# A change to a kernel

A Trainium2 kernel in raw Bass. Each change is traced through the code before it is run; then its result is given, and at the end why.

## The inputs

From the reference program:

~~~python
D_MODEL = 1024
BATCH = 1
SEQ = 256
DEPTH = 4
GRID_W = 64
CTX_LEN = 256
N_MIXERS = 3
EPS = 1e-6
NEG_INF = -1e30
ROPE_BASE = 10000.0
ADA_STD = 0.02
A_HEADS = 16
A_KV_HEADS = 4
A_HEAD_DIM = 64
A_WINDOW = 128
A_BLOCK = 128
A_WIDTH = A_HEADS * A_HEAD_DIM
A_KV_WIDTH = A_KV_HEADS * A_HEAD_DIM
A_IN = 2 * A_WIDTH + 2 * A_KV_WIDTH
B_HEADS = 8
B_NOPE = 128
B_ROPE = 64
B_VDIM = 128
B_Q_RANK = 256
B_KV_RANK = 128
B_BLOCK = 128
B_WIDTH = B_HEADS * B_VDIM
B_IN = B_Q_RANK + B_KV_RANK + B_ROPE + B_WIDTH
C_HEADS = 4
C_QK_DIM = 128
C_V_DIM = 256
C_QK_WIDTH = C_HEADS * C_QK_DIM
C_WIDTH = C_HEADS * C_V_DIM
C_CONV = 5
C_CHUNK = 128
C_IN = 2 * C_QK_WIDTH + 3 * C_WIDTH + 4 * C_HEADS
F_BIAS = 3.0
DEPTH_2 = 1
HEAD_DIM = 64
NSA_HEADS = 8
NSA_KV_GROUPS = 2
SWA_HEADS = 8
SWA_KV_GROUPS = 2
FOX_HEADS = 8
MIX_WIDTH = 8 * HEAD_DIM
N_BRANCH = 3
Q_BLOCK = 128
CMP_LEN = 32
CMP_STRIDE = 16
CMP_HIDDEN = 256
SLC_LEN = 64
SLC_TOPK = 8
NSA_WINDOW = 256
SWA_WINDOW = 128
def setup_inputs(seed=0):
    out = dict(first_inputs(seed))
    for name, value in second_inputs(seed + 1).items():
        if name != "x":
            out[name + "_2"] = value
    return out
def setup_inputs(seed=0):
    import zlib
    import numpy as np
    out = dict(_drawn_inputs(seed))
    spreads = {}
    factors = {'l0_sink': 8.0,
     'l1_g_qa': 3.462,
     'l3_sink': 8.0,
     'norm_mix_2': 3.319,
     'qk_gain_2': 5.247,
     'cmp_pos_2': 4.487,
     'sinks_2': 22.164,
     'conv_b_2': 6.197,
     'norm_ffn_2': 4.503}
    for name, (base, spread) in spreads.items():
        noise = np.random.default_rng([zlib.crc32(name.encode()), seed]).standard_normal(out[name].shape)
        drawn = base * np.exp(spread * noise) if base else spread * noise
        out[name] = jnp.asarray(drawn.astype(out[name].dtype))
    for name, factor in factors.items():
        out[name] = (out[name] * factor).astype(out[name].dtype)
    return out
~~~

## The kernel

This version passes the check below. Parts that the changes do not touch are left out, as marked.

~~~python
from contextlib import ExitStack
import numpy as np
import concourse.bass as bass
from concourse import mybir
F32 = mybir.dt.float32
ALU = mybir.AluOpType
ACT = mybir.ActivationFunctionType
AX_X = mybir.AxisListType.X
P = 128
D = 1024
DC = D // P
SEQ = 256
LT = SEQ // P
TILES = 2 * LT
HALF = 512
STRIP = 32
BLOCK = DC * HALF
RING = 3
# ... lines 19 to 23 left out
PADS = 6
# ... lines 25 to 29 left out
B_HEADS, B_NOPE, B_ROPE, B_V = 8, 128, 64, 128
B_QR, B_KVR = 256, 128
C_HEADS, C_QK, C_V, C_TAPS = 4, 128, 256, 5
HEADS2, DIM2 = 8, 64
# ... lines 34 to 39 stand in the diff
SC_PARTS = 8
HEADS_TURNED = (12, 14, 18)
P_ORDER = [(0, 0), (1, 0), (0, 1), (1, 1)] + [(b, t) for b in range(2, 7) for t in range(2)]
EARLY = 4
START_BANKS = [0, 1] + [4, 5, 6, 7, 2, 3, 0, 1]
TURNED_EARLY = 6
SWAPS = 4
# ... lines 47 to 49 left out
KINDS = ("window", "latent", "mlstm", "window")
NEXT = (1, 2, 3, "s")
MODULATION_STEPS = [("ada", _i, 8, 3 * _i) for _i in range(4)] + [("turn", 0, 0, 11)]
BESIDE = {0: [("z", 1, 4, 0), ("z", 2, 4, 2), ("z", 3, 4, 4), ("ada", 0, 8, 6), ("ada", 1, 8, 9), ("z", 4, 4, 10),
              ("z", 5, 4, 14), ("z", 6, 4, 16), ("ada", 2, 8, 18), ("z", 7, 4, 19), ("ada", 3, 8, 22), ("turn", 0, 0, 24)],
          1: MODULATION_STEPS, 2: MODULATION_STEPS, 3: [("z", _i, 4, 2 * _i - 2) for _i in range(1, 8)]}
# ... lines 56 to 59 left out
def weight_blocks():
    blocks = []
    blocks += [(f"0 ada {i}", BLOCK) for i in range(EARLY)]
    for layer, kind in enumerate(KINDS):
        if kind == "window":
            names = ("q0", "ada 4", "q1", "ada 5", "kv", "z0") if layer == 0 else ("q0", "q1", "kv", "z0")
            blocks += [(f"{layer} {n}", BLOCK) for n in names]
            blocks += [(f"{layer + (what == 'ada')} {what}{'' if what == 'z' else ' '}{i}", BLOCK) for what, i in BESIDE_BLOCKS[layer]]
        elif kind == "latent":
            blocks += [(f"{layer} down", BLOCK), (f"{layer} z0", BLOCK), (f"{layer} z1", BLOCK),
                       (f"{layer} uq", 2 * B_HEADS * (B_NOPE + B_ROPE)),
                       (f"{layer} ukv", B_HEADS * (B_NOPE + B_V))]
        else:
            blocks += [(f"{layer} v0", BLOCK), (f"{layer} gates", DC * 16)]
            blocks += [(f"{layer} {n}", BLOCK) for n in ("qk0", "qk1", "v1", "o0", "o1", "z0", "z1")]
        if kind != "window":
            blocks += [(f"{layer + 1} ada {i}", BLOCK) for i in range(EARLY)]
        if layer + 1 < len(KINDS):
            blocks += [(f"{layer} out0", BLOCK), (f"{layer + 1} ada 4", BLOCK), (f"{layer} out1", BLOCK), (f"{layer + 1} ada 5", BLOCK)]
        else:
            blocks += [(f"{layer} out0", BLOCK), (f"{layer} out1", BLOCK)]
    blocks += [(f"s p{i}", BLOCK) for i in range(6)] + [("s small", DC * 32), ("s p6", BLOCK)]
    blocks += [("s m0", BLOCK), ("s cmp_k", BLOCK), ("s cmp_v", BLOCK), ("s m1", BLOCK), ("s cmp_w2", 4 * DIM2)]
# ... lines 83 to 89 stand in the diff
WINDOW_QKV = {3: [("q", _c) for _c in range(8)] + [("k", 0), ("k", 1)] + [("v", _t) for _t in range(4)]}
WINDOW_QKV[0] = WINDOW_QKV[3][8:]
LATENT_Q = [entry for _c in range(4) for entry in (("rope", _c), ("nope", 2 * _c), ("nope", 2 * _c + 1))]
QK_TURNS = [(4, 5), (6, 7), (18,), (8, 9), (10, 11), (12, 13), (14, 15), (0, 1), (2, 3), (16, 17)]
# ... lines 94 to 123 left out
        last = layer == len(KINDS) - 1
# ... lines 125 to 173 left out
STAGES = {}
# ... lines 175 to 185 left out
BANK_OF, BEFORE, _holder, _last = [], [], {}, -1
# ... lines 187 to 197 left out
    elif _g in BESIDE_GROUPS:
# ... lines 199 to 204 left out
V_UPTO = [0]
# ... lines 206 to 225 left out
def build(nc, dram, out):
    with ExitStack() as ctx:
# ... lines 228 to 230 left out
        def flag(name):
            if name not in sems:
                sems[name] = ctx.enter_context(nc.semaphore(name.replace(" ", "_")))
            return sems[name]
        ring = sbuf("ring", [P, RING, BLOCK])
# ... lines 236 to 260 left out
        X, XN, HT, QT, KT, V, Z, R = (region(i) for i in range(8))
# ... lines 262 to 269 left out
        down = V[:, 0:4 * 384].rearrange("p (t n) -> p t n", t=TILES)
# ... lines 271 to 286 left out
        near = XN.rearrange("p (u n) -> p u n", n=P)
        decay_rows = [[probs[:, 0, 0:HALF], probs[:, 1, 0:HALF]], [probs[:, 2, 0:HALF], probs_t[:, 0, :]], [HT[:, 0:HALF], HT[:, HALF:2 * HALF]]]
        decay_turned = HT[:, 2 * HALF:4 * HALF].rearrange("p (s n) -> p s n", s=2)
        oT = feats(R)
        neg_top, floor = logf, gsum
        gate_logits, small_logits = probs_t[0:16, 1, :], probs_t[:, 1, 0:SEQ]
        hT2 = HT[:, 0:2048].rearrange("p (c t) -> p c t", c=DC)
        qk = region(3, 2)[:, 0:2 * 2432].rearrange("p (t n) -> p t n", t=LT)
        vv = KT[:, 768:768 + 2 * 1184].rearrange("p (t n) -> p t n", t=LT)
        qkT = region(5, 2)[:, 0:19 * SEQ].rearrange("p (c t) -> p c t", c=19)
        squares = [(X[:, 2048:4096], XN[:, 3200:3584]), (HT[:, 2048:4096], XN[:, 3584:3968])]
        branch_rows = Z[:, 768:768 + 2 * PAIRS * 260].rearrange("p (s n) -> p s n", s=2 * PAIRS)
        branch_turned = Z[:, 2328:2328 + PAIRS * HALF].rearrange("p (s n) -> p s n", s=PAIRS)
        o2T = QT[:, 0:3072].rearrange("p (c t) -> p c t", c=12)
        bias = R.rearrange("p (h j) -> p h j", h=16)
        rev_hot = XN[0:BUCKETS, 2048:2432]
        rev_mask = XN[0:16, 2432:2816]
        rev = XN[0:16, 2816:3200]
        merge = [[arena[:, 4096 * m + 2048 + D * t:4096 * m + 2048 + D * (t + 1)] for t in range(LT)]
                 for m in range(3)]
        merged = XN[:, 0:2048].rearrange("p (t n) -> p t n", t=LT)
        mergedT = hT2
        act = region(3, 2)[:, 0:FFC * SEQ].rearrange("p (c t) -> p c t", c=FFC)
# ... lines 310 to 315 stand in the diff
        hid = KT[:, 3136:3136 + 512].rearrange("p (w n) -> p w n", w=2)
        hidT = KT[:, 3648:3648 + 120].rearrange("p (w k n) -> p w k n", w=2, k=2)
        kc = KT[0:30, 3768:3832]
        vc = KT[0:N_CMP, 3832:3960].rearrange("p (g d) -> p g d", g=2)
        kcT = KT[:, 3960:3975]
# ... lines 321 to 325 left out
        negc_rows = [XN[64 * e:64 * e + 8, 0:2048].rearrange("p (r t) -> p r t", r=8) for e in range(2)]
        negcT = [probs_t[64 * e:64 * e + 8, 0, 0:SEQ] for e in range(2)]
        cst = lambda i: consts[:, P * i:P * (i + 1)]
        ident, turn, ones, upto, since = (cst(i) for i in range(5))
        cos, sin = consts[:, 6 * P:6 * P + SEQ], consts[:, 6 * P + SEQ:]
        vcol = lambda name: vec[:, VECTORS[name][0]:VECTORS[name][0] + VECTORS[name][1]]
# ... lines 332 to 338 stand in the diff
        far_scratch = nc.dram_tensor("far_scratch", (8, 8), F32, kind="Internal").ap()
        parts_made, parts_v, parts_a, sums_made = flag("parts_made"), flag("parts_v"), flag("parts_a"), flag("sums_made")
        made, saved_v, saved_a = flag("made"), flag("saved_by_vector"), flag("saved_by_scalar")
        weights_in = [flag(f"weights_in_{i}") for i in range(RING)]
# ... lines 343 to 355 left out
        def wait_saved(eng, stage, upto_group=None):
            groups = groups_of(stage)
            by_v, by_a = saved_counts(groups[-1 if upto_group is None else upto_group - 1] + 1)
# ... lines 359 to 364 left out
        def rows(t):
            return slice(t * P, (t + 1) * P)
        attention = {}
        window, first_pair, n_pairs = {}, {}, 0
        for layer in (0, 3):
            pairs = []
# ... lines 371 to 382 left out
        for t in range(TILES):
            lat = t < LT
            keys = slice(0, 2 * SEQ) if lat else slice(SEQ, 2 * SEQ)
            for h in range(B_HEADS):
                at, cols = slice(64 * (h % 2), 64 * (h % 2) + 64), slice(B_V * h, B_V * (h + 1))
# ... lines 388 to 395 left out
        for kind in ("sliding", "forget", "selected"):
            for t in (1, 0):
                n = P * (t + 1)
                for q in range(2):
                    for part in ("selected", "window") if kind == "selected" else (kind,):
                        i = ("selected", "window", "sliding", "forget").index(part)
                        values = []
                        for j in range(2):
# ... lines 404 to 409 left out
                            branch_pairs.append(dict(
                                part=part, t=t, n=n, heads=heads, queries=qc, keys=kc_at,
# ... lines 412 to 415 left out
                        branch_quads.append(dict(
                            part=part, t=t, first=part != "window", last=part != "selected",
# ... lines 418 to 498 left out
        def beside(layer):
            products, turns, tanhs, z_saves, ada_saves = {}, {}, {}, {}, {}
            for what, i, per_step, start in BESIDE[layer]:
# ... lines 502 to 509 left out
                elif i == EARLY - 1:
# ... lines 511 to 528 left out
                                   vcol(gain)[:, 4 * (i % 2) + j:4 * (i % 2) + j + 1], None) for j in range(4)]
        def turned_qk(i, ps):
            gain_of = lambda c: half_gain[:, 8 + c // 4:9 + c // 4] if c < 12 else \
                vcol("gain")[:, (5 if c < 16 else 1 if c < 18 else 3):][:, 0:1]
# ... lines 533 to 538 stand in the diff
        def _(pe):
            mm = nc.tensor.matmul
            def begin(g):
                assert g == groups_begun[0], (g, groups_begun, GROUP_STAGE[g])
                groups_begun[0] += 1
                return free_bank(g)
            def free_bank(g):
# ... lines 546 to 551 left out
                return bank[BANK_OF[g]]
            def weights(name):
                i = BLOCK_AT[name]
                pe.wait_ge(weights_in[i % RING], 16 * (i // RING + 1))
                return ring[:, i % RING, :]
            def project(g, pairs, out=None, stop_inc=True):
                ps = begin(g)
                dst = ps[0:pairs[0][0].shape[1], 0:pairs[0][1].shape[1]]
                for k, (a, b) in enumerate(pairs):
                    last = mm(dst, a, b, start=(k == 0), stop=(k == len(pairs) - 1))
# ... lines 562 to 585 left out
            def modulation_products(layer, i, done=True):
                which, blocks = modulation_of(i)
# ... lines 588 to 593 left out
                for k in range(DC):
                    if (layer, i) == (0, 0) and k % (DC // 2) == 0:
                        pe.wait_ge(flag("first_half_in") if k == 0 else weights_in[0], 16)
# ... lines 597 to 607 left out
            def modulation_turn(layer, which):
                g, n = modulation_group(layer, "turn" if which == "early" else "late turn"), 2 * EARLY if which == "early" else 4
                pe.wait_ge(saved_v, V_UPTO[modulation_group(layer, which) + 1])
# ... lines 611 to 671 left out
            def cumulated():
# ... lines 673 to 676 left out
                mm(ps[:, 8:16], upto, logf[:, 1, :], start=False, stop=True).then_inc(made, 1)
# ... lines 678 to 727 left out
            def branch_products(i):
                m, half, t = branch_of[i]
                pe.wait_ge(b_saved, 8 * (BRANCH_ORDER.index(m) + 1))
# ... lines 731 to 872 left out
            def attend_window(layer):
                pairs, p0 = window[layer], first_pair[layer]
# ... lines 875 to 892 left out
                def outputs(k):
# ... lines 894 to 898 left out
                    dst = o_bank[(k0 + k) % 2]
# ... lines 900 to 967 left out
            def seven_products(layer, b, between=None):
                at, g = FIRST_QUAD[layer] + b, STAGES[f"{layer} quads"][b]
                w = weights(f"{layer} {QUADS[layer][b]}").rearrange("p (k n) -> p k n", k=DC)
                t1, t2, t4 = weight_sums[layer][b]
                s1, s2, s3, s4 = token_sums[layer]
                by_feature = QUADS[layer][b][0] == "q"
                def product(i, tokens, columns):
                    for j in range(2):
                        for k in range(4):
                            if at == 0 and i < 2 and j == 0:
                                wait_saved(pe, "0 hT", 4 * i + k + 1)
                            left, right = (columns, tokens) if by_feature else (tokens, columns)
# ... lines 980 to 984 left out
                product(0, part_of(hT, 0, 0), part_of(w, 0, 0)).then_inc(parts_made, 1)
                product(1, part_of(hT, 0, 1), part_of(w, 0, 1)).then_inc(parts_made, 1)
# ... lines 987 to 993 left out
                product(2, s2, t2).then_inc(parts_made, 1)
                if b:
                    pe.wait_ge(saved_v, V_UPTO[STAGES[f"{layer} quads"][b - 1] + 1])
                product(3, s1, t1).then_inc(parts_made, 1)
                pe.wait_ge(parts_a, at + 1)
                pe.wait_ge(sums_made, 4 * at + 3)
                product(4, s3, part_of(w, 1, 0)).then_inc(parts_made, 1)
                pe.wait_ge(parts_v, 6 * at + 1)
                product(5, s4, part_of(w, 1, 1)).then_inc(parts_made, 1)
# ... lines 1003 to 1005 left out
                product(6, part_of(hT, 1, 1), t4).then_inc(made, 1)
                weights_done()
            def output_projection(layer, tiles):
                groups, src = y_groups(layer), oT if KINDS[layer] == "mlstm" else qT
# ... lines 1010 to 1052 left out
            for layer, kind in enumerate(KINDS):
# ... lines 1054 to 1086 left out
                elif kind == "latent":
# ... lines 1088 to 1110 left out
                    groups = list(groups_of(f"{layer} v"))
# ... lines 1112 to 1118 left out
                else:
# ... lines 1120 to 1131 left out
                    pe.wait_ge(saved_v, V_UPTO[g + 1])
# ... lines 1133 to 1142 left out
                    groups = list(groups_of(f"{layer} z"))
# ... lines 1144 to 1157 left out
            groups = groups_of("s p")
            for at, (i, t) in enumerate(P_ORDER):
# ... lines 1160 to 1166 left out
                if (i, t) == (6, 0):
                    wait_saved(pe, "s p", 12)
                    pe.wait_ge(saved_v, V_UPTO[STAGES["s small logits"][0] + 1])
# ... lines 1170 to 1195 left out
            groups = groups_of("s out")
            for t in range(LT):
                wait_tile("s yT", t)
                for half in range(2):
                    token_major([groups[2 * t + half]], f"s out{half}", mergedT, [t])
# ... lines 1201 to 1207 left out
            def gated_products(f, ps, cols, parts=range(2)):
                w = weights(f"s ff{f // 2}")
                for part in parts:
                    for k in range(DC):
                        a = k * HALF + SEQ * part + P * (f % 2)
                        last = mm(ps[:, SEQ * part + cols.start:SEQ * part + cols.stop], w[:, a:a + P], hT2[:, k, cols],
                                  start=(k == 0), stop=(k == DC - 1))
                return last
            groups = groups_of("s ff")
            wait_tile("s h2T", 0)
            gated_products(0, free_bank(groups[0]), rows(0))
            gated_products(1, free_bank(groups[1]), rows(0), (0,))
            turn_tile("s h2T", 1, 4 * 4 + LT)
            gated_products(1, bank[BANK_OF[groups[1]]], rows(0), (1,))
            wait_tile("s h2T", 1)
            for f, g in enumerate(groups):
# ... lines 1224 to 1247 stand in the diff
            steps = flag("vector_step")
            taken = [0]
            def step(ins):
                taken[0] += 1
                return ins.then_inc(steps, 1)
            def settle():
                dve.wait_ge(steps, taken[0])
            def wait_made(g):
                dve.wait_ge(made, g + 1)
                return bank[BANK_OF[g]]
            def save(stage, outputs, part=None):
                for i, g in enumerate(groups_of(stage)):
                    if not owner(g, "v") or (part is not None and i not in part):
                        continue
                    ps = wait_made(g)
                    for dst, src, by, plus in outputs(i, ps):
                        if by is None:
                            last = vec_op.tensor_copy(dst, src)
                        elif plus is None:
                            last = vec_op.tensor_scalar(dst, src, by, None, ALU.mult)
                        else:
                            last = vec_op.tensor_scalar(dst, src, by, plus, ALU.mult, ALU.add)
# ... lines 1270 to 1281 left out
            def beside_step(layer, i):
                z_saves, ada_saves = beside(layer)[3:5]
                if i in z_saves:
                    gate_feature_values(layer, LT if layer == 3 else TILES, z_saves[i])
                    dve.wait_ge(saved_v, V_UPTO[z_group(layer, z_saves[i]) + 1])
                if i in ada_saves:
                    save_modulation(layer + 1, ada_saves[i])
            def scale_columns(layer):
                dve.wait_ge(saved_v, V_UPTO[modulation_group(layer, "turn") + 1])
# ... lines 1291 to 1294 left out
            def scale_gates(layer):
                dve.wait_ge(saved_v, V_UPTO[modulation_group(layer, "late turn") + 1])
# ... lines 1297 to 1321 left out
            def rotate(a, b):
                for i in range(a, b):
                    dst, other = swaps[i][2], swapped[:, i % SWAPS, :]
# ... lines 1325 to 1328 left out
                    vec_op.tensor_tensor(dst, dst, other, ALU.add).then_inc(flag("rotated"), 1)
# ... lines 1330 to 1340 left out
            def attend_window(layer):
                pairs, p0 = window[layer], first_pair[layer]
# ... lines 1343 to 1420 left out
            def save_cumulated_turn():
# ... lines 1422 to 1425 left out
                dve.wait_ge(saved_v, V_UPTO[g + 1])
# ... lines 1427 to 1450 left out
            def compressed_maxima():
                dve.wait_ge(saved_v, V_UPTO[STAGES["s sc"][0] + 1])
# ... lines 1453 to 1458 left out
                for t in (1, 0):
                    vec_op.tensor_tensor(cscore[:, t], cscore[:, t], cstat[:, t, 0, :].unsqueeze(2).broadcast_to([P, HEADS2, N_CMP]),
                                         ALU.subtract).then_inc(flag("cshift_ready"), 1)
# ... lines 1462 to 1480 left out
            def save_branch(i):
                (m, half, t), g = branch_of[i], STAGES["s branch"][i]
                cols = slice(HALF * half, HALF * (half + 1))
# ... lines 1484 to 1486 left out
                dst = merged[:, t, cols] if m == BRANCH_ORDER[0] else branch_tmp
                vec_op.scalar_tensor_tensor(dst, merge[m][t][:, cols], 1.0, ps[:, :], ALU.add, ALU.mult).then_inc(saved_v, 1)
                if m != BRANCH_ORDER[0]:
                    dve.wait_ge(saved_v, V_UPTO[g + 1])
# ... lines 1491 to 1556 left out
            def finish_log_forget(rows_of, target, value):
                dve.wait_ge(flag("softplus"), value)
                dve.wait_ge(flag("forget_ready"), value)
                vec_op.tensor_tensor(target, target, rows_of, ALU.subtract).then_inc(flag("logf_ready"), 1)
            def add_tokens(layer):
                wait_saved(dve, f"{layer} hT")
                s1, s2, s3, s4 = token_sums[layer]
# ... lines 1564 to 1568 left out
                vec_op.tensor_tensor(s4, part_of(hT, 0, 1), s2, ALU.subtract).then_inc(flag("token_sums_ready"), 1)
            def combine(layer, b, between):
# ... lines 1571 to 1573 left out
                def add(dst, i, term, have):
                    dve.wait_ge(parts_v, 6 * at + have)
                    return vec_op.scalar_tensor_tensor(dst, pair_of(part_bank(layer, b, i)[:, :]), scale, term, ALU.mult, ALU.add)
                if b:
                    dve.wait_ge(saved_v, V_UPTO[STAGES[f"{layer} quads"][b - 1] + 1])
# ... lines 1579 to 1598 left out
            def mlstm(layer):
# ... lines 1600 to 1605 left out
                dve.wait_ge(saved_v, V_UPTO[g + 1])
# ... lines 1607 to 1611 left out
                vec_op.memset(Z[:, 0:PADS * 520], 0.0).then_inc(flag("pad_cleared"), 1)
# ... lines 1613 to 1615 left out
                def convolve(c, taps):
                    w = lambda j: vcol("conv")[:, C_TAPS * c + j:C_TAPS * c + j + 1]
                    pad, dst = qk_pad[:, c % PADS], qT[:, c, :].rearrange("p (s t) -> p s t", s=2)
                    for j in taps:
                        if j == 0:
                            dve.wait_ge(parts_v, 6 * (FIRST_QUAD[layer] + c // 4) + 6)
                            dve.wait_ge(saved_v, V_UPTO[STAGES[f"{layer} quads"][c // 4] + 1])
# ... lines 1623 to 1672 left out
                dve.wait_ge(saved_v, V_UPTO[g + 1])
# ... lines 1674 to 1707 left out
                def products(i):
# ... lines 1709 to 1711 left out
                    for d in range(2):
                        row, cols = decay_rows[i % 3][d], q["used"][d]
# ... lines 1714 to 1725 left out
                def both_directions(i):
                    q, s = decay[i], 2 * i % SLOTS
                    d = 1 - q["base"]
                    base, other, cols = decay_rows[i % 3][q["base"]], decay_rows[i % 3][d], q["used"][d]
# ... lines 1730 to 1732 left out
                def save_output(i):
                    q = decay[i]
                    cols = slice(C_V * q["h"], C_V * (q["h"] + 1))
# ... lines 1736 to 1738 left out
                def normalise_head(j):
                    t, h = j // C_HEADS, j % C_HEADS
                    dve.wait_ge(flag("roots_done"), root_at[f"{layer} head {j}"])
                    cols = slice(C_V * h, C_V * (h + 1))
                    vec_op.scalar_tensor_tensor(o[:, t, cols], o[:, t, cols], rstd[:, 16 + 4 * t + h:17 + 4 * t + h],
                                                z[:, t, cols], ALU.mult, ALU.mult).then_inc(flag("heads_normed"), 1)
# ... lines 1745 to 1766 left out
            def residual(layer, tiles):
                groups = y_groups(layer)
                def gated(i):
                    half, t = i // tiles, i % tiles
                    ps = wait_made(groups[i])
                    dve.wait_ge(flag("y_squared"), y_before[layer] + i + 1)
                    cols = slice(HALF * half, HALF * (half + 1))
                    vec_op.tensor_tensor(y[:, t, cols], ps[:, :], gate_rows[:, t // LT, cols], ALU.mult).then_inc(saved_v, 1)
# ... lines 1775 to 1779 left out
                for t in range(tiles):
# ... lines 1781 to 1784 left out
                    dve.wait_ge(saved_v, V_UPTO[groups[tiles + t] + 1])
# ... lines 1786 to 1806 left out
            for layer, kind in enumerate(KINDS):
# ... lines 1808 to 1849 left out
                elif kind == "latent":
# ... lines 1851 to 1853 left out
                    wait_saved(dve, f"{layer} down")
# ... lines 1855 to 1858 left out
                    def open_gate(b, i):
                        k = 4 * b + i
                        dst = quad_target(layer, b, *((0, 0), (1, 1), (0, 1), (1, 0))[i])
                        dve.wait_ge(flag("z_tanh"), z_before[layer] + k + 1)
                        dve.wait_ge(parts_v, 6 * (FIRST_QUAD[layer] + b) + min(6, (1, 5, 6, 7)[i]))
                        if i == 3:
                            dve.wait_ge(saved_v, V_UPTO[STAGES[f"{layer} quads"][b] + 1])
# ... lines 1866 to 1920 left out
            dve.wait_ge(saved_v, V_UPTO[STAGES["s small"][0] + 1])
# ... lines 1922 to 1948 left out
            for i, g in enumerate(groups_of("s out")):
                t, half = i // 2, i % 2
                cols = slice(HALF * half, HALF * (half + 1))
                ps = wait_made(g)
                vec_op.tensor_tensor(x[:, t, cols], x[:, t, cols], ps[:, :], ALU.add).then_inc(saved_v, 1)
# ... lines 1954 to 1961 left out
            for f, g in enumerate(groups_of("s ff")):
                ps = wait_made(g)
                w = lambda j: vcol("ff_conv")[:, 3 * f + j:3 * f + j + 1]
                dst = ff_pre[:, f % 2, :]
                step(vec_op.tensor_scalar(dst, ps[:, 0:SEQ], w(2), vcol("ff_bias")[:, f:f + 1], ALU.mult, ALU.add))
                settle()
                step(vec_op.scalar_tensor_tensor(dst[:, 1:SEQ], ps[:, 0:SEQ - 1], w(1), dst[:, 1:SEQ], ALU.mult, ALU.add))
                settle()
                vec_op.scalar_tensor_tensor(dst[:, 2:SEQ], ps[:, 0:SEQ - 2], w(0), dst[:, 2:SEQ], ALU.mult, ALU.add)\
# ... lines 1971 to 1981 stand in the diff
            def wait_made(g):
                sc.wait_ge(made, g + 1)
                return bank[BANK_OF[g]]
            def save(stage, outputs, part=None):
                for i, g in enumerate(groups_of(stage)):
                    if not owner(g, "a") or (part is not None and i not in part):
                        continue
                    ps = wait_made(g)
                    for dst, src, by, plus in outputs(i, ps):
                        if by is None:
                            last = act_op(dst, src, ACT.Copy)
                        else:
                            last = act_op(dst, src, ACT.Identity, bias=0.0 if plus is None else plus, scale=by)
# ... lines 1995 to 2023 left out
            def attend_window(layer):
                pairs, p0 = window[layer], first_pair[layer]
# ... lines 2026 to 2069 left out
            def attend_branches():
# ... lines 2071 to 2078 left out
                def save_turned(i):
# ... lines 2080 to 2083 left out
                    act_op(branch_turned[:, i % PAIRS, 0:w], turned_bank[i % 2][:, 0:w], ACT.Copy).then_inc(b_tsaved, 1)
# ... lines 2085 to 2100 left out
            def save_hidden(w):
                ps = wait_made(STAGES["s hid"][w])
                act_op(hid[:, w, :], ps[:, 0:CMP_HID], ACT.Copy).then_inc(saved_a, 1)
# ... lines 2104 to 2140 left out
            def save_first_part(layer, b):
                at = FIRST_QUAD[layer] + b
                sc.wait_ge(parts_made, 6 * at + 1)
                act_op(first_part, part_bank(layer, b, 0)[:, :], ACT.Copy, scale=QUAD_SCALE[layer]).then_inc(parts_a, 1)
            def mlstm(layer):
# ... lines 2146 to 2150 left out
                def save_v(t):
                    ps = wait_made(groups_of(f"{layer} v")[t])
                    act_op(v[:, t, 0:HALF], ps[:, :], ACT.Copy).then_inc(saved_a, 1)
# ... lines 2154 to 2191 left out
                def save_turned(i):
# ... lines 2193 to 2196 left out
                    act_op(decay_turned[:, i % 2, 0:w], turned_bank[i % 2][:, 0:w], ACT.Copy).then_inc(d_tsaved, 1)
# ... lines 2198 to 2241 left out
            for layer, kind in enumerate(KINDS):
# ... lines 2243 to 2263 left out
                elif kind == "latent":
                    for t, g in enumerate(groups_of(f"{layer} down")):
# ... lines 2266 to 2270 left out
                        act_op(down[:, t, :], ps[:, 0:384], ACT.Copy).then_inc(saved_a, 1)
# ... lines 2272 to 2306 left out
            for k in range(2):
                act_op(shifted[0:64, 1, k, :], ps[64 * k:64 * k + 64, 0:SEQ], ACT.Copy)
                last = act_op(shifted[64:128, 1, k, 0:SEQ - 1], ps[64 * k:64 * k + 64, 1:SEQ], ACT.Copy)
# ... lines 2310 to 2319 left out
            for t in range(LT):
                sc.wait_ge(saved_v, V_UPTO[STAGES["s out"][2 * t + 1] + 1])
                square_x(t)
                if t == 0:
                    save("s h2T", turned_pair("norm_ffn"), range(0, 2))
            save("s h2T", turned_pair("norm_ffn"), range(2, 4))
            for f in range(FFC):
                sc.wait_ge(flag("ff_pre_ready"), f + 1)
# ... lines 2328 to 2333 stand in the diff
            taken = [0]
            def step(ins):
                taken[0] += 1
                ins.then_inc(steps, 1)
                pool.wait_ge(steps, taken[0])
# ... lines 2339 to 2354 left out
            def weight_differences(layer, b):
                at, block = FIRST_QUAD[layer] + b, BLOCK_AT[f"{layer} {QUADS[layer][b]}"]
                w = ring[:, block % RING, :].rearrange("p (k n) -> p k n", k=DC)
                t1, t2, t4 = weight_sums[layer][b]
                pool.wait_ge(weights_in[block % RING], 16 * (block // RING + 1))
                if b:
                    pool.wait_ge(parts_made, 6 * at - 2)
                nc.gpsimd.tensor_tensor(t1, part_of(w, 1, 0), part_of(w, 0, 0), ALU.subtract).then_inc(sums_made, 1)
                pool.wait_ge(sums_made, 4 * at + 1)
                nc.gpsimd.tensor_tensor(t2, part_of(w, 1, 1), t1, ALU.subtract).then_inc(sums_made, 1)
                nc.gpsimd.tensor_tensor(part_of(w, 1, 0), part_of(w, 1, 1), part_of(w, 1, 0), ALU.subtract).then_inc(sums_made, 1)
            def last_difference(layer, b):
                at, block = FIRST_QUAD[layer] + b, BLOCK_AT[f"{layer} {QUADS[layer][b]}"]
                w = ring[:, block % RING, :].rearrange("p (k n) -> p k n", k=DC)
                t1, t2, t4 = weight_sums[layer][b]
# ... lines 2370 to 2372 left out
                nc.gpsimd.tensor_tensor(t4, part_of(w, 0, 1), t2, ALU.subtract).then_inc(sums_made, 1)
# ... lines 2374 to 2382 left out
            def gates_out(layer):
                pool.wait_ge(saved_v, V_UPTO[STAGES[f"{layer} gate"][0] + 1])
# ... lines 2385 to 2465 left out
            pool.wait_ge(saved_v, V_UPTO[STAGES["s rev"][0] + 1])
# ... lines 2467 to 2472 left out
            for i, q in enumerate(branch_pairs):
# ... lines 2474 to 2477 left out
                for e in range(2):
                    row, s = branch_rows[:, 2 * (i % PAIRS) + e, 0:q["n"]], 2 * i % SLOTS + e
                    if q["gates"][e] is None:
                        nc.gpsimd.tensor_scalar(row, row, stat[:, 3, s:s + 1], None, ALU.mult).then_inc(b_norm, 1)
                    else:
# ... lines 2483 to 2488 stand in the diff
            for i, (_, used) in enumerate(BLOCKS):
                if i >= RING:
                    if i - RING < len(block_free_at):
                        used_by, value = block_free_at[i - RING]
                        sp.wait_ge(used_by, value)
                    else:
                        sp.wait_ge(flag("down_used"), i - RING - len(block_free_at) + 1)
                if i == 0:
                    sp.dma_start(ring[:, 0, 0:used // 2], dram["stream"][0, :, 0:used // 2]).then_inc(flag("first_half_in"), 16)
                a = 0 if i else used // 2
                sp.dma_start(ring[:, i % RING, a:used], dram["stream"][i, :, a:used])\
                  .then_inc(weights_in[i % RING], 16)
                if i == 0:
                    sp.dma_start(consts[:, :], dram["consts"]).then_inc(flag("constants_in"), 16)
                    sp.dma_start(vec[:, :], dram["vectors"]).then_inc(flag("constants_in"), 16)
                if i == 0:
                    sp.dma_start(x[:, 0:LT, :], dram["x"].rearrange("(t p) d -> p t d", p=P)).then_inc(flag("x_in"), 16)
                    sp.dma_start(x[:, LT:TILES, :], dram["ctx"].rearrange("(t p) d -> p t d", p=P)).then_inc(flag("x_in"), 16)
# ... lines 2507 to 2517 stand in the diff
def spread(v):
    return np.broadcast_to(np.asarray(v).reshape(1, -1), (P, np.asarray(v).size))
def block_of(w):
    k, n = w.shape
    return w.reshape(k // P, P, n).transpose(1, 0, 2).reshape(P, -1)
def lay_out_weights(w):
    out = {}
    for layer, kind in enumerate(KINDS):
# ... lines 2526 to 2531 left out
        if kind == "window":
            q = w_in[:, :1024].reshape(D, A_HEADS, A_DIM)[:, Q_ORDER, :].reshape(D, 1024)
# ... lines 2534 to 2536 left out
        elif kind == "latent":
            kpe = w_in[:, 384:448]
            out[f"{layer} down"] = block_of(np.concatenate([w_in[:, :384], kpe, kpe], axis=1))
# ... lines 2540 to 2551 left out
    at, cols = 0, {}
# ... lines 2553 to 2555 left out
        cols[n] = w_in[:, at:at + k]
# ... lines 2557 to 2571 left out
    gate, up, down = (np.asarray(w[n])[0] for n in ("w_gate_2", "w_up_2", "w_down_2"))
    for i in range(FFC // 2):
        at = slice(2 * P * i, 2 * P * (i + 1))
# ... lines 2575 to 2661 left out
~~~

## The check

Each version is built for the chip and then run in the instruction-level simulator with its race detector on. The run must end, and the outputs must be finite and agree with the reference within bounds. A version can fail by a data race, a semaphore race, a deadlock, NaN or inf, wrong values, a read of memory that it has not written, or a refusal by the build. The simulator fills memory that was never written with NaN and refuses most reads of bytes that still belong to an earlier tile.

## Change 1, to the kernel above

~~~diff
--- before.py
+++ after.py
@@ -34,6 +34,9 @@
 N_CMP, CMP_LEN, CMP_STRIDE, CMP_HID = 15, 32, 16, 256
 FF = 2816
 FFC = FF // P
+DOWN_BLOCKS = (FFC + 3) // 4
+DOWN_PAIRS = [list(range(2 * _i, min(2 * _i + 2, FFC // 2))) for _i in range(DOWN_BLOCKS)]
+DOWN_ORDER, LAST_ORDER = (0, 1, 5, 2, 3, 4, 6), (0, 1, 2, 3, 5, 4, 6)
 BUCKETS = 32
 BRANCH_ORDER = (1, 2, 0)
 BEFORE_BRANCHES = 5
@@ -83,7 +86,7 @@
     blocks += [(f"s m{i}", BLOCK) for i in range(2, 6)]
     blocks += [(f"s branch{i}", BLOCK) for i in BRANCH_ORDER] + [("s out0", BLOCK), ("s out1", BLOCK)]
     blocks += [(f"s ff{i}", BLOCK) for i in range(FFC // 2)]
-    blocks += [(f"s down{i}", D * min(4, FFC - 4 * i)) for i in range((FFC + 3) // 4)]
+    blocks += [(f"s down{i}", D * min(4, FFC - 4 * i)) for i in range(DOWN_BLOCKS)]
     return blocks
 BLOCKS = weight_blocks()
 BLOCK_AT = {name: i for i, (name, _) in enumerate(BLOCKS)}
@@ -310,6 +313,11 @@
         ff_pre = V[:, 0:2 * SEQ].rearrange("p (b t) -> p b t", b=2)
         ff_act = V[:, 512:512 + 2 * SEQ].rearrange("p (b t) -> p b t", b=2)
         branch_tmp = V[:, 1024:1024 + HALF]
+        act_parts = act[:, :, :].rearrange("p (a k) (t n) -> p a k t n", k=2, t=2)
+        act_sums = [r.rearrange("p (a n) -> p a n", n=P) for r in
+                    (XN[:, 0:1408], XN[:, 1408:2816], KT[:, 1536:2944], HT[:, 2048:3456])]
+        down_sums = [[r[:, 1024 * i:1024 * (i + 1)].rearrange("p (a n) -> p a n", n=HALF) for i in range(3)] for r in (Z, R)]
+        down_first, down_total, down_other = (V[:, 1536 + HALF * i:1536 + HALF * (i + 1)] for i in range(3))
         spare = gate_rows.rearrange("p r d -> p (r d)")
         shifted = spare[:, 0:1024].rearrange("p (w g t) -> p w g t", w=2, g=2)
         windows = spare[:, 1024:2048].rearrange("p (w c s) -> p w c s", w=2, c=16)
@@ -332,7 +340,8 @@
         bank = [ctx.enter_context(nc.psum_tensor(f"bank{i}", [P, HALF], F32)) for i in range(8)]
         score_bank, turned_bank = [bank[4], bank[5]], [bank[3], bank[6]]
         o_bank = [bank[2], bank[7]]
-        ff_banks = [bank[4], bank[5], bank[6], bank[7]]
+        ff_banks = [bank[i] for i in (4, 5, 7, BANK_OF[STAGES["s ff"][FFC - 4]], BANK_OF[STAGES["s ff"][FFC - 3]], 6,
+                                      BANK_OF[STAGES["s ff"][FFC - 2]])]
         scratch = nc.dram_tensor("rev_scratch", (P, 16, 384), F32, kind="Internal").ap()
         g_scratch = nc.dram_tensor("g_scratch", (8, HALF), F32, kind="Internal").ap()
         gate_scratch = nc.dram_tensor("gate_scratch", (2, DC, P), F32, kind="Internal").ap()
@@ -533,6 +542,9 @@
             return [(qkT[:, c, :], ps[:, SEQ * j:SEQ * (j + 1)], gain_of(c), None) for j, c in enumerate(QK_TURNS[i])]
         def turned_merged(i, ps):
             return [(mergedT[:, 4 * (i % 2):4 * (i % 2) + 4, rows(i // 2)], ps[:, :].rearrange("p (c t) -> p c t", c=4), 0.5, None)]
+        def down_block(i):
+            n = len(DOWN_PAIRS[i])
+            return ring[:, BLOCK_AT[f"s down{i}"] % RING, 0:2 * D * n].rearrange("p (a k h n) -> p a k h n", a=n, k=2, h=2)
         block = ctx.enter_context(nc.Block())
         block_free_at, groups_begun, modulations = [], [0], []
         @block.tensor
@@ -1224,24 +1236,43 @@
                 gated_products(f, begin(g), rows(1) if f < 2 else slice(0, SEQ)).then_inc(made, 1)
                 if f % 2:
                     weights_done()
-            late = FFC - FFC % 4
-            for f in range(late):
-                w = weights(f"s down{f // 4}")
-                pe.wait_ge(saved_v, V_UPTO[groups[f] + 1])
-                for t in range(LT):
-                    for half in range(2):
-                        a = D * (f % 4) + HALF * half
-                        last = mm(ff_banks[2 * t + half][:, :], act[:, f, rows(t)], w[:, a:a + HALF], start=(f == 0), stop=False)
-                if f % 4 == 3:
-                    last.then_inc(flag("down_used"), 1)
-            w = weights(f"s down{late // 4}")
-            for t in range(LT):
-                for half in range(2):
-                    for f in range(late, FFC):
-                        pe.wait_ge(saved_v, V_UPTO[groups[f] + 1])
-                        a = D * (f % 4) + HALF * half
-                        last = mm(ff_banks[2 * t + half][:, :], act[:, f, rows(t)], w[:, a:a + HALF], start=False, stop=(f == FFC - 1))
-                    last.then_inc(flag("sum_made"), 1)
+            def down_products(i, product, pairs):
+                w = down_block(i)
+                s1, s2, s3, s4 = act_sums
+                t1, t2, t4 = down_sums[i % 2]
+                for a in pairs:
+                    b = a - DOWN_PAIRS[i][0]
+                    left, right = ((act_parts[:, a, 0, 0, :], w[:, b, 0, 0, :]), (act_parts[:, a, 1, 0, :], w[:, b, 1, 0, :]),
+                                   (s2[:, a, :], t2[:, b, :]), (s1[:, a, :], t1[:, b, :]), (s3[:, a, :], w[:, b, 0, 1, :]),
+                                   (s4[:, a, :], w[:, b, 1, 1, :]), (act_parts[:, a, 1, 1, :], t4[:, b, :]))[product]
+                    last = mm(ff_banks[product][:, :], left, right, start=(a == 0), stop=(a == FFC // 2 - 1))
+                return last
+            def down_ready(i, product):
+                if product == 2:
+                    pe.wait_ge(flag("down_sums"), 3 * i + 2)
+                elif product == 3:
+                    pe.wait_ge(saved_v, V_UPTO[groups[FFC - 2] + 1])
+                    pe.wait_ge(flag("down_sums"), 3 * i + 1)
+                elif product == 4:
+                    pe.wait_ge(flag("down_differences"), i + 1)
+                elif product == 6:
+                    pe.wait_ge(flag("down_sums"), 3 * i + 3)
+                if 2 <= product <= 5:
+                    pe.wait_ge(flag("act_sums"), i + 1)
+            for i in range(DOWN_BLOCKS - 2):
+                weights(f"s down{i}")
+                pe.wait_ge(saved_v, V_UPTO[groups[4 * i + 3] + 1])
+                for product in DOWN_ORDER:
+                    down_ready(i, product)
+                    last = down_products(i, product, DOWN_PAIRS[i])
+                last.then_inc(flag("down_used"), 1)
+            pe.wait_ge(saved_v, V_UPTO[groups[FFC - 1] + 1])
+            for product in LAST_ORDER:
+                for i in range(DOWN_BLOCKS - 2, DOWN_BLOCKS):
+                    weights(f"s down{i}")
+                    down_ready(i, product)
+                    last = down_products(i, product, DOWN_PAIRS[i])
+                last.then_inc(flag("sum_made"), 1)
         @block.vector
         def _(dve):
             vec_op = nc.vector
@@ -1971,11 +2002,50 @@
                     .then_inc(flag("ff_pre_ready"), 1)
                 dve.wait_ge(flag("ff_gelu"), f + 1)
                 vec_op.tensor_tensor(act[:, f, :], ps[:, SEQ:2 * SEQ], ff_act[:, f % 2, :], ALU.mult).then_inc(saved_v, 1)
-            for t in range(LT):
-                for half in range(2):
-                    cols = slice(HALF * half, HALF * (half + 1))
-                    dve.wait_ge(flag("sum_made"), 2 * t + half + 1)
-                    vec_op.tensor_tensor(x[:, t, cols], x[:, t, cols], ff_banks[2 * t + half][:, :], ALU.add).then_inc(flag("out_ready"), 1)
+            for i in range(DOWN_BLOCKS):
+                n, w = len(DOWN_PAIRS[i]), down_block(i)
+                t1, t2, t4 = (r[:, 0:n, :] for r in down_sums[i % 2])
+                at = BLOCK_AT[f"s down{i}"]
+                dve.wait_ge(weights_in[at % RING], 16 * (at // RING + 1))
+                if i >= 2:
+                    dve.wait_ge(flag("down_used"), i - 1)
+                vec_op.tensor_tensor(t1, w[:, :, 0, 1, :], w[:, :, 0, 0, :], ALU.subtract).then_inc(flag("down_sums"), 1)
+                dve.wait_ge(flag("down_sums"), 3 * i + 1)
+                vec_op.tensor_tensor(t2, w[:, :, 1, 1, :], t1, ALU.subtract).then_inc(flag("down_sums"), 1)
+                dve.wait_ge(flag("down_sums"), 3 * i + 2)
+                vec_op.tensor_tensor(t4, w[:, :, 1, 0, :], t2, ALU.subtract).then_inc(flag("down_sums"), 1)
+            out_of = lambda t, half: x[:, t, HALF * half:HALF * (half + 1)]
+            def add_part(dst, i, term):
+                return vec_op.tensor_tensor(dst, term, ff_banks[i][:, :], ALU.add)
+            def add(dst, term):
+                return vec_op.tensor_tensor(dst, dst, term, ALU.add)
+            def part_made(i):
+                dve.wait_ge(flag("sum_made"), LAST_ORDER.index(i) + 1)
+            part_made(0)
+            step(add_part(out_of(0, 0), 0, out_of(0, 0)))
+            settle()
+            part_made(1)
+            add_part(out_of(0, 0), 1, out_of(0, 0)).then_inc(flag("out_ready"), 1)
+            part_made(2)
+            dve.wait_ge(flag("first_down_saved"), 1)
+            step(add_part(down_total, 2, down_first))
+            settle()
+            step(add(out_of(0, 1), down_total))
+            part_made(3)
+            settle()
+            step(add_part(out_of(0, 1), 3, out_of(0, 1)))
+            step(add_part(out_of(1, 1), 3, out_of(1, 1)))
+            settle()
+            part_made(5)
+            add_part(out_of(0, 1), 5, out_of(0, 1)).then_inc(flag("out_ready"), 1)
+            part_made(4)
+            step(add_part(down_other, 4, down_total))
+            settle()
+            add(out_of(1, 1), down_other).then_inc(flag("out_ready"), 1)
+            step(add(out_of(1, 0), down_other))
+            settle()
+            part_made(6)
+            add_part(out_of(1, 0), 6, out_of(1, 0)).then_inc(flag("out_ready"), 1)
         @block.scalar
         def _(sc):
             act_op = nc.scalar.activation
@@ -2328,6 +2398,8 @@
                 if f >= 2:
                     sc.wait_ge(saved_v, V_UPTO[STAGES["s ff"][f - 2] + 1])
                 act_op(ff_act[:, f % 2, :], ff_pre[:, f % 2, :], ACT.Gelu_apprx_tanh).then_inc(flag("ff_gelu"), 1)
+            sc.wait_ge(flag("sum_made"), 1)
+            act_op(down_first, ff_banks[0][:, :], ACT.Copy).then_inc(flag("first_down_saved"), 1)
         @block.gpsimd
         def _(pool):
             steps = flag("gpsimd_step")
@@ -2483,6 +2555,24 @@
                         nc.gpsimd.tensor_scalar(row, row, stat[:, 3, s:s + 1], q["gates"][e], ALU.mult, ALU.mult).then_inc(b_norm, 1)
             for t in range(LT):
                 root_of_x(f"s ffn {t}")
+            def add_acts(i):
+                a, b = DOWN_PAIRS[i][0], DOWN_PAIRS[i][-1] + 1
+                s1, s2, s3, s4 = (r[:, a:b, :] for r in act_sums)
+                part = lambda k, t: act_parts[:, a:b, k, t, :]
+                pool.wait_ge(saved_v, V_UPTO[STAGES["s ff"][2 * b - 1] + 1])
+                nc.gpsimd.tensor_tensor(s3, part(0, 0), part(0, 1), ALU.subtract)
+                step(nc.gpsimd.tensor_tensor(s1, part(0, 1), part(1, 1), ALU.add))
+                step(nc.gpsimd.tensor_tensor(s2, s1, part(0, 0), ALU.subtract))
+                nc.gpsimd.tensor_tensor(s4, part(1, 0), s2, ALU.subtract).then_inc(flag("act_sums"), 1)
+            def subtract_down(i):
+                at, w = BLOCK_AT[f"s down{i}"], down_block(i)
+                pool.wait_ge(weights_in[at % RING], 16 * (at // RING + 1))
+                pool.wait_ge(flag("down_sums"), 3 * i + 1)
+                nc.gpsimd.tensor_tensor(w[:, :, 0, 1, :], w[:, :, 1, 1, :], w[:, :, 0, 1, :], ALU.subtract).then_inc(flag("down_differences"), 1)
+            for i in range(DOWN_BLOCKS):
+                add_acts(i)
+            for i in range(DOWN_BLOCKS):
+                subtract_down(i)
         @block.sync
         def _(sp):
             sp.dma_start(cond[:, :, :], dram["cond"]).then_inc(flag("cond_in"), 16)
@@ -2507,11 +2597,10 @@
                 if i == BLOCK_AT["0 q0"]:
                     sp.dma_start(masks[:, :, :].rearrange("p s k -> p (s k)"), dram["masks"][0]).then_inc(flag("first_masks_in"), 16)
                     sp.dma_start(table[:, :], dram["table"]).then_inc(flag("table_in"), 16)
-            for t in range(LT):
-                for half in range(2):
-                    cols = slice(HALF * half, HALF * (half + 1))
-                    sp.wait_ge(flag("out_ready"), 2 * t + half + 1)
-                    sp.dma_start(out[0, rows(t), cols], x[:, t, cols]).then_inc(flag("out_written"), 16)
+            for i, (t, half) in enumerate(((0, 0), (0, 1), (1, 1), (1, 0))):
+                cols = slice(HALF * half, HALF * (half + 1))
+                sp.wait_ge(flag("out_ready"), i + 1)
+                sp.dma_start(out[0, rows(t), cols], x[:, t, cols]).then_inc(flag("out_written"), 16)
             sp.wait_ge(flag("out_written"), 16 * 2 * LT)
 def columns_of(v):
     return np.asarray(v).reshape(-1, P).T
~~~

### Trace

1. The hunks, in order.
- Constants: `DOWN_BLOCKS` = (22+3)//4 = 6. `DOWN_PAIRS` = [0,1],[2,3],[4,5],[6,7],[8,9],[10]. Two product orders are added.
- Block list: same count, new name for the bound.
- New SBUF views: `act_parts`; `act_sums` in XN, XN, KT, HT; `down_sums` in Z and R; `down_first/total/other` in V[1536:3072].
- `ff_banks`: seven banks, namely 4, 5, 7, bank of ff group 18, bank of group 19, 6, bank of group 20.
- `down_block`: ring slot viewed as [a, k, h, 512].
- PE: seven products per pair. Waits on `down_sums`, `down_differences`, `act_sums`, `saved_v`; increments `down_used` and `sum_made`.
- Vector: three weight differences per block, then the combination into `x`, with `out_ready`.
- Scalar: copy of `ff_banks[0]`, with `first_down_saved`.
- GpSimd: `add_acts`, then in-place `subtract_down`.
- Sync: output order (0,0),(0,1),(1,1),(1,0).

2. Algebra. A11=part(0,0), A12=part(1,0), A21=part(0,1), A22=part(1,1); Bkh=w[k,h].
- s1=A21+A22, s2=s1−A11, s3=A11−A21, s4=A12−s2.
- t1=B12−B11, t2=B22−t1, t4=B21−t2, and in place T3=B22−B12.
- Products: P0=A11B11, P1=A12B21, P2=s2t2, P3=s1t1, P4=s3T3, P5=s4B22, P6=A22t4.
- Outputs: out(0,0)=P0+P1; total=P0+P2; out(0,1)=total+P3+P5; out(1,1)=P3+total+P4; out(1,0)=total+P4+P6.
- A11 coefficient in out(0,1): B11−t2+t2−B22+B22 needs care. P0 gives B11, P2 gives −t2, and P5 gives +B22 (s4 contains +A11). The sum is B11−B22+B12−B11+B22 = B12, as required.
- A22 in out(1,0): t2+t4 = B21. A21: t2−T3 = B11.
This is the Winograd form and it holds.

3. Space and overlap. Regions are 4096 floats (`X[:, 2048:4096]`).
- `act` is region(3,2)[0:5632], which is QT plus KT[0:1536]. s3 starts at KT 1536 and ends at 2944, clear of `act`.
- s4 in HT[2048:3456] lies beside `hT2` = HT[0:2048].
- Each sum view holds 11×128 = 1408 floats.
- V[1536:3072] starts where `branch_tmp` ends.
- `down_block` reads 4096 floats for n=2. For i=5 it reads 2048, equal to D·min(4,2).
Every view fits what is loaded.

4. Old users of XN, KT, HT, Z, R. The first GpSimd write waits for `saved_v` of ff group 3. That save follows PE's "s out" and h2T turns through `made`. The Vector writes to Z and R come after its whole ff loop. Whether `square_x` or the norm keeps data in XN is in lines left out; the printed h2T consumers all precede ff group 0.

5. PSUM banks. The `BANK_OF` rule is left out. The passing code owned 4–7 for the down sums, so the ff groups use other banks.
- Product 3 (bank of group 18) waits `saved_v` through group 20.
- Product 4 (group 19) follows product 3 in both orders.
- Product 6 (group 20) also follows product 3.
- Products 0 and 1 at i=0 use banks 4 and 5 after group 3's save, as before. Products 2 and 5 use banks 7 and 6.
Each bank has one group, with `start=(a == 0)` on pair 0 and `stop` on pair 10. In the last stage i=4 (pairs 8, 9) precedes i=5 (pair 10). Distinctness of the banks of groups 18, 19, 20 rests on the unprinted rule.

6. Does Scalar's read of bank 4 overlap Vector's? `act_op(down_first, ff_banks[0]...)` waits only `sum_made`≥1. Vector does `part_made(0)`, which is also `sum_made`≥1, and then `add_part(out_of(0, 0), 0, out_of(0, 0))`, which reads `ff_banks[0][:, :]`. Both are released by the same increment, on product 0's last matmul.
- Vector's wait on `first_down_saved` comes only after `part_made(2)`, two bank reads later.
- Scalar waits on nothing from Vector; `vector_step` is not waited there.
The Trainium skill, "PSUM — Partial Sum Buffer", states that two engines on the same bank × quadrant at once raise `PSUM_COLLISION`, ScalarE-read with VectorE-read included. Both reads cover all 128 partitions of bank 4 with no semaphore between them. The suspicion stays open: an unordered bank conflict on every schedule.

7. `down_sums` counts. Vector increments 3 per block: 1,2,3 at i=0; 7,8,9 at i=2; 16,17,18 at i=5.
- PE product 3 waits 3i+1 (t1), product 2 waits 3i+2 (t2), product 6 waits 3i+3 (t4).
- Reuse of `down_sums[i % 2]`: i=2 waits `down_used`≥1, and i=5 waits ≥4. PE gives 4 increments for i=0..3, each on product 6's last matmul. The skill page "TensorE: Matmul & The Clock Gate" states that matmuls end in program order, so that increment covers the block.
The counts match.

8. In-place T3. GpSimd overwrites w[:,:,0,1,:] after `down_sums`≥3i+1. The only Vector read of B12 is t1, so it is finished. PE reads that part only in product 4, after `down_differences`≥i+1. Concurrent reads of B22 are SBUF reads. Slot reloads wait `down_used`, which follows product 6 (t4 done) and product 4 (T3 done), so all three engines have left the slot.

9. GpSimd sums.
- s3 carries no increment of its own. s1's `step` wait follows it, on the same partitions per core. `act_sums` is raised three instructions later by s4.
- s2 reads s1 after a step wait, and s4 reads s2 after a step wait.
- Act readiness: i=0 waits group 3; i=4 (b=10) waits group 19; i=5 (b=11) waits group 21.
All operands are in SBUF and legal for GpSimd. The s3 signal leans on queue order alone, which is a weaker doubt than step 6.

10. Deadlock.
- Ring waits: down0..2 are freed through `block_free_at`, assuming it ends at the last ff block as before. Down3 needs `down_used`≥1, down4 ≥2, down5 ≥3.
- Vector i=3 needs weights of down3 (`down_used` 1) and `down_used`≥2. PE i=1 needs only Vector i=1.
- Vector i=5 needs 4; PE i=3 needs Vector i=3 and `down_differences` 4.
- `add_acts` depends only on ff saves, which never wait on the down stage.
- The last stage needs down4 and down5 in slots freed by counts 2 and 3.
`sum_made` reaches 7 and `out_ready` reaches 4, so no cycle forms.

11. Final Vector chain. `part_made` maps through `LAST_ORDER`: product 5 needs 5, product 4 needs 6, product 6 needs 7. Each read-after-write on `x`, `down_total` and `down_other` has a `settle()`. Each instruction has at most one PSUM input. The `out_ready` order (0,0),(0,1),(1,1),(1,0) equals the DMA order. Banks read by Vector differ from those PE still writes, given step 5.

12. Weighing. Algebra, counts, space and ring turnover close. The fault that is certain on every schedule is step 6: Scalar's copy and Vector's first add both read bank 4, both released by `sum_made`≥1 with nothing ordering them. Below it rank the unsignalled s3 write and the extra fp32 rounding of the seven-product form, both only possible. The forecast is failure by a PSUM bank conflict, counted as a data race; a pass would need the detector to let two reads through.

Verdict before the run: it fails with a data race (chance of passing: 25 in 100).

### Result

The version failed with a data race.

~~~text
PsumBankConflict: PSUM bank conflict (core 0): Activation READ(bank4) and the earlier DVE READ(bank4) both use PSUM bank 4, partitions 0-31, and nothing orders them: the earlier instruction is DVE instruction #1562 and engine Activation is only synchronized with DVE instructions through #1555.
Prior Instruction I-8354 : DVE TensorTensor wait:S[sum_made]>=1 out=[dt.float32@arena_set:[[32768, 128], [1, 512]]] in=[dt.float32@arena_set:[[32768, 128], [1, 512]], dt.float32@bank4_set:[[512, 128], [1, 512]]] op=AluOpType.add  update:S[vector_step]++1
Current Instruction I-10032 : ACT Activation wait:S[sum_made]>=1 out=[dt.float32@arena_set+22016:[[32768, 128], [1, 512]]] in=[dt.float32@bank4_set:[[512, 128], [1, 512]], 0, 1, 0] func=ActivationFunctionType.Copy  update:S[first_down_saved]++1
~~~

## Trying a fix

Step 6 found this fault: Activation's `act_op(down_first, ...)` (I-10032) and DVE's first `add_part` (I-8354) both read `bank4` after the same `sum_made`>=1. Moving Vector's existing `first_down_saved` wait ahead of that add orders the pair; no other `ff_banks` entry is read by Scalar.

~~~diff
--- before.py
+++ after.py
@@ -2023,4 +2023,5 @@
                 dve.wait_ge(flag("sum_made"), LAST_ORDER.index(i) + 1)
             part_made(0)
+            dve.wait_ge(flag("first_down_saved"), 1)
             step(add_part(out_of(0, 0), 0, out_of(0, 0)))
             settle()
@@ -2028,5 +2029,4 @@
             add_part(out_of(0, 0), 1, out_of(0, 0)).then_inc(flag("out_ready"), 1)
             part_made(2)
-            dve.wait_ge(flag("first_down_saved"), 1)
             step(add_part(down_total, 2, down_first))
             settle()
~~~

Scalar reads bank 4 after product 0, and Vector reads it only after that copy has completed, so the two reads are ordered. Scalar's copy waits on nothing that Vector raises later than its weight differences, so no cycle forms. The same wait still covers the later read of `down_first`. Counts and space are unchanged. What remains is a fault hidden behind the first one, such as rounding or an unprinted bank rule, which seems unlikely. Chance of passing: 88 in 100.

The patched version passed the check.

The run confirms that ordering Vector's first add after Scalar's copy clears the check; the patched version was not run on a chip. It cures the fault with one moved wait and keeps the whole change; it gives up only Vector adding products 0 and 1 before that copy has completed. "no other `ff_banks` entry is read by Scalar" holds for the down stage alone: `turned_bank[1]` is bank 6, which Scalar's `save_turned` reads earlier.

## Why change 1 failed

The deciding rule comes from the Trainium skill, "PSUM — Partial Sum Buffer": two engines on one bank × quadrant at once collide, a read against a read included. Before the change Vector alone read the final sums, so no second reader had to be ordered. A chip would be harmed when the two reads overlap, since that page measured `PSUM_COLLISION` and mostly wrong read data for this pairing.

The trace in hindsight. Step 6 decided it. Three sentences are wrong as written, though none changes its step's conclusion. Step 4's "the printed h2T consumers all precede ff group 0" is too strong: the `gated_products` of every ff group read `hT2`, and `turn_tile("s h2T", 1, ...)` comes after the first products of group 0. That turn still comes before group 0 raises `made`, and so before the save of group 3 for which GpSimd waits. Step 2's first expression for the A11 coefficient should read B11−t2+B22, which is what its next sentences sum. Step 10's "PE i=1 needs only Vector i=1" leaves out GpSimd: `down_ready` also makes PE wait for `act_sums`≥2 and `down_differences`≥2, and these close no cycle. Step 4 (old users of XN), step 5 (the `BANK_OF` rule) and step 10 (the end of `block_free_at`) rested on left-out lines. The patched version keeps the s3 write without its own increment, the three reused ff banks and the seven-product rounding, so the simulator accepts all three.

To carry over. When a change lets a second engine access a PSUM bank, check that semaphore waits, direct or through another engine, order the two accesses wherever they share a bank × quadrant, two reads included. Both waiting on the same matmul increment orders each after TensorE but not against each other, and two reads of one bank × quadrant by different engines collide when they overlap in time.
